# A change to a kernel

A Trainium2 kernel in Tile. Each change is traced through the code before it is run; then its result is given, and at the end why.

## The inputs

From the reference program:

~~~python
D_MODEL = 1024
BATCH = 1
SEQ = 256
DEPTH = 2
GRID_W = 64
CTX_LEN = 256
N_MIXERS = 3
NORM_EPS = 1e-6
ATTN_HEADS = 8
ATTN_KV_HEADS = 2
ATTN_HEAD_DIM = D_MODEL // ATTN_HEADS
ATTN_GROUP = ATTN_HEADS // ATTN_KV_HEADS
ROPE_THETA = 10000.0
Q_BLOCK = 128
S5_GROUP = 16
S5_GROUPS = D_MODEL // S5_GROUP
S5_STATE = 64
S5_CHUNK = 128
S5_DT_MIN = 1e-3
S5_DT_MAX = 1e-1
SSD_INNER = 2 * D_MODEL
SSD_HEAD_DIM = 64
SSD_HEADS = SSD_INNER // SSD_HEAD_DIM
SSD_GROUPS = 4
SSD_HEADS_PER_GROUP = SSD_HEADS // SSD_GROUPS
SSD_STATE = 128
SSD_CONV = 5
SSD_CHUNK = 128
SSD_CONV_CH = SSD_INNER + 2 * SSD_GROUPS * SSD_STATE
SSD_PROJ = SSD_INNER + SSD_CONV_CH + 2 * SSD_HEADS
SSD_DT_MIN = 1e-3
SSD_DT_MAX = 1e-1
MOE_GROUPS = 4
MOE_EXPERTS_PER_GROUP = 8
MOE_EXPERTS = MOE_GROUPS * MOE_EXPERTS_PER_GROUP
MOE_TOP_K = 2
MOE_HIDDEN = 256
kernel_name = 'hybrid_gqa_s5_ssd_hmoe_prefix_dit'
~~~

The reference program's inputs, by name, type and shape:

~~~text
x: float32 [1, 256, 1024]
c: float32 [1, 1024]
ctx: float32 [1, 256, 1024]
c_ctx: float32 [1024]
mod_w: float32 [2, 1024, 6144]
mod_b: float32 [2, 6144]
norm1_g: float32 [2, 1024]
norm2_g: float32 [2, 1024]
attn_w_qkv: float32 [1, 1024, 1536]
attn_q_gain: float32 [1, 128]
attn_k_gain: float32 [1, 128]
attn_w_o: float32 [1, 1024, 1024]
s5_a_re: float32 [1, 2, 64, 64]
s5_a_im: float32 [1, 2, 64, 64]
s5_log_dt: float32 [1, 2, 64]
s5_b_re: float32 [1, 2, 64, 64, 16]
s5_b_im: float32 [1, 2, 64, 64, 16]
s5_c_re: float32 [1, 2, 64, 16, 64]
s5_c_im: float32 [1, 2, 64, 16, 64]
s5_d: float32 [1, 1024]
s5_w_glu: float32 [1, 1024, 2048]
s5_b_glu: float32 [1, 2048]
ssd_w_in: float32 [0, 1024, 5184]
ssd_conv_w: float32 [0, 5, 3072]
ssd_conv_b: float32 [0, 3072]
ssd_dt_bias: float32 [0, 2, 32]
ssd_a_log: float32 [0, 2, 32]
ssd_d: float32 [0, 32]
ssd_norm_g: float32 [0, 2048]
ssd_w_out: float32 [0, 2048, 1024]
moe_w_group: float32 [2, 1024, 4]
moe_b_group: float32 [2, 4]
moe_w_router: float32 [2, 1024, 32]
moe_b_router: float32 [2, 32]
moe_w_gate: float32 [2, 32, 1024, 256]
moe_w_up: float32 [2, 32, 1024, 256]
moe_w_down: float32 [2, 32, 256, 1024]
~~~

## The kernel

This version passes the check below. Parts that the changes do not touch are left out, as marked.

~~~python
import math
from contextlib import ExitStack
import numpy as np
import concourse.bass as bass
import concourse.tile as tile
from concourse import mybir
F32 = mybir.dt.float32
BF = mybir.dt.bfloat16
I32 = mybir.dt.int32
AF = mybir.ActivationFunctionType
OP = mybir.AluOpType
AX = mybir.AxisListType
PSUM = bass.MemoryType.PSUM
DRAM = bass.MemoryType.DRAM
D = 1024
KT = 8
HD = 128
# ... lines 18 to 21 left out
class Core:
    def __init__(self, ctx, tc, a, ring_bufs):
        self.tc, self.nc, self.a, self.ctx = tc, tc.nc, a, ctx
        self.flip = 0
        nc = self.nc
        self.cp = ctx.enter_context(tc.tile_pool(name="const", bufs=1))
        self.ring = ctx.enter_context(tc.tile_pool(name="ring", bufs=ring_bufs))
        self.dp = ctx.enter_context(tc.tile_pool(name="dram", bufs=1, space=DRAM))
        cp = self.cp
        self.ident = cp.tile([128, 128], F32, name="ident")
        jp = cp.tile([128, 128], F32, name="jp")
        nc.gpsimd.iota(jp, pattern=[[1, 128]], base=0, channel_multiplier=-1,
                       allow_small_or_imprecise_dtypes=True)
        nc.vector.tensor_scalar(self.ident, jp, 0.0, None, op0=OP.is_equal)
        self.before = cp.tile([128, 128], BF, name="before")
        nc.vector.tensor_scalar(self.before, jp, 0.0, None, op0=OP.is_gt)
# ... lines 38 to 45 left out
    def fetch(self, src, n):
        t = self.ring.tile([128, SLOTF], F32, name="ring", tag="ring").rearrange("p (k n) -> p k n", k=n)
        self.nc.sync.dma_start(t, src)
        return t
    def evac(self, out, in_):
        self.flip ^= 1
        if self.flip:
            self.nc.vector.tensor_copy(out, in_)
        else:
            self.nc.scalar.activation(out, in_, AF.Copy)
class Mod:
    def __init__(self, core):
        self.core, self.psum = core, None
        nc, cp, a = core.nc, core.cp, core.a
        self.cT = cp.tile([128, KT, 32], F32, name="cT")
        nc.vector.memset(self.cT, 0.0)
        cc = cp.tile([128, 2, KT], F32, name="cc")
        nc.scalar.dma_start(cc[:, 0, :], a["c"].rearrange("o (p k) -> p (o k)", p=128))
        nc.scalar.dma_start(cc[:, 1, :], a["c_ctx"].rearrange("(p k) -> p k", p=128))
        nc.scalar.activation(self.cT[:, :, 0:2].rearrange("p k j -> p j k"), cc, AF.Silu)
        self.bank, self.tiles, self.sb = {}, {}, {}
        self.bias(0, 0)
    def load(self, i, ch):
        c = self.core
        for q in range(4):
            n = D * ch + 256 * q
            self.tiles[i, ch, q] = c.fetch(c.a["mod_w"][i].rearrange("(p k) n -> p k n", p=128)[:, :, n:n + 256], KT)
    def chunk(self, i, ch):
        c = self.core
        nc = c.nc
        b, half = ch // 2, ch % 2
        if half == 0:
            self.bank[i, b] = self.psum.tile([128, 512], F32, name="gv", tag="gv")
        for k in range(KT):
            for q in range(4):
                nc.tensor.matmul(self.bank[i, b][32 * q:32 * q + 32, 256 * half:256 * half + 256],
                                 self.cT[:, k, :], self.tiles[i, ch, q][:, k, :],
                                 start=(k == 0), stop=(k == KT - 1), skip_group_check=True)
        if half:
            mb = self.sb[i, b]
            nc.vector.tensor_add(mb, mb, self.bank[i, b])
            if b or i:
                for j in range(2):
                    dst = c.mv[i, j, 2048 * b:2048 * b + 2048].rearrange("(h q n) -> q h n", h=2, q=4)
                    nc.gpsimd.dma_start(dst, mb[j:j + 97:32, :].rearrange("q (h n) -> q h n", h=2))
            if (i, b) != (1, 2):
                self.bias(i + (b + 1) // 3, (b + 1) % 3)
    def bias(self, i, b):
# ... lines 94 to 101 left out
    def columns(self, i, g, name):
# ... lines 103 to 109 left out
        nc.vector.scalar_tensor_tensor(col[:, 1, :, 0:2], col[:, 1, :, 0:2], 1.0,
                                       gg[:, :, None].to_broadcast([128, KT, 2]), op0=OP.add, op1=OP.mult)
        return col
    def row(self, i, j, ch, out):
        c = self.core
        c.nc.gpsimd.dma_start(out, c.mv[i, j:j + 1, ch * D:ch * D + D].to_broadcast([128, D]))
def rstd(c, out, ss, n):
    nc = c.nc
    w = out.shape[1]
# ... lines 119 to 192 stand in the diff
                        nc.scalar.activation(uT[:, kk, s], p[:, s], AF.Identity, bias=col[:, 0, kk, j:j + 1],
                                             scale=col[:, 1, kk, j:j + 1])
                    else:
                        nc.vector.tensor_scalar(uT[:, kk, s], p[:, s], col[:, 1, kk, j:j + 1], col[:, 0, kk, j:j + 1],
# ... lines 197 to 203 stand in the diff
            i = 1 if b == 2 else 0
            acc = bank("acc")
# ... lines 206 to 220 stand in the diff
            else:
                s5 = sq.rearrange("p h (a s f) -> p h a s f", a=2, s=2)
                q5 = q.rearrange("p h (a s f) -> p h a s f", a=2, s=2)
                sn = tab[:, t - 2, 1, i, :].rearrange("p (a s f) -> p a s f", a=2, s=2)
                for w in range(2):
                    nc.vector.tensor_mul(s5[:, :, :, w, :], q5[:, :, :, 1 - w, :],
                                         sn[:, None, :, w, :].to_broadcast([128, n, 2, 32]))
                nc.vector.tensor_mul(q, q, tab[:, t - 2, 0, i:i + 1, :].to_broadcast([128, n, HD]))
                nc.vector.tensor_add(q, q, sq)
            rot[t, b] = q
        qT = {}
        def turn_k(t):
            p = bank("pt")
            for g in range(2):
# ... lines 235 to 241 stand in the diff
            c.evac(x, p.rearrange("p (h d) -> p h d", h=4))
            qT[t, g] = x
# ... lines 244 to 277 stand in the diff
        def out(t):
            j = 1 if t < 2 else 0
            acc = [bank("acc") for _ in range(2)]
            for h in range(8):
# ... lines 282 to 294 stand in the diff
        for n in range(12):
            if 0 <= n - 3 < 8:
                scores((n - 3) % 4, (n - 3) // 4)
# ... lines 298 to 317 stand in the diff
        self.c, self.layer, self.tiles_j, self.wk, self.ps = c, layer, tiles, wk, ps
        tiles = self.tiles = [n for n, _ in tiles]
        self.nt = nt = len(tiles)
        nc, a, i = c.nc, c.a, layer
        self.ts = c.dp.tile([128 * nt, D], F32, name=f"ts{i}")
        self.tab = c.dp.tile([ROUNDS * 2048, 1], I32, name=f"tab{i}")
        self.ys = c.dp.tile([2048, D], F32, name=f"ys{i}")
        self.wr = wk.tile([128, KT, 64], F32, name="wr")
# ... lines 326 to 331 left out
        fill = wk.tile([128, ROUNDS * 16], I32, name="fill")
# ... lines 333 to 335 left out
        self.st = wk.tile([128, 2], F32, name="st")
# ... lines 337 to 349 left out
        nc.gpsimd.iota(self.tok, pattern=[[128, nt]], base=0, channel_multiplier=1)
    def bank(self, tag, bufs):
        return self.ps.tile([128, 512], F32, name=tag, tag=tag, bufs=bufs)
# ... lines 353 to 364 left out
        c, nc, wk = self.c, self.c.nc, self.wk
        h = c.h[self.tiles[n]]
        shift, scale, _ = self.scale_rows(j)
        t = wk.tile([128, D], F32, name="t", tag="t4", bufs=4)
        nc.scalar.activation(t, h, AF.Square, accum_out=self.st[:, 0:1])
# ... lines 370 to 384 left out
        lg = wk.tile([128, 128], F32, name="lg", tag="lg")
# ... lines 386 to 390 left out
        c, nc, wk, nt = self.c, self.c.nc, self.wk, self.nt
        V = nc.vector
        def new(name, *shape, dt=F32):
            return wk.tile([128, *shape], dt, name=name)
# ... lines 395 to 409 left out
        V.tensor_reduce(gw, gx, axis=AX.X, op=OP.add)
# ... lines 411 to 415 left out
        V.tensor_reduce(em, el, axis=AX.X, op=OP.max)
        V.tensor_tensor(el, el, bc(em[:, :, None], nt, 8), op=OP.subtract)
        nc.scalar.activation(el, el, AF.Exp)
        V.tensor_reduce(esum, el, axis=AX.X, op=OP.add)
# ... lines 420 to 423 left out
        m2, o2 = first_max(el, self.pref8, 8, "b")
        self.w = w = new("w", 2, nt)
        den = new("den", nt)
        V.tensor_tensor(den, m1, m2, op=OP.add)
# ... lines 428 to 448 left out
        V.tensor_scalar(self.rounds, cnt, 63.0, None, op0=OP.add)
        V.tensor_scalar(self.rounds, self.rounds, 6, None, op0=OP.arith_shift_right)
# ... lines 451 to 461 left out
        inr, pi, rf = new("inr", 2, nt), new("pi", 2, nt, dt=I32), new("rf", 2, nt)
        V.tensor_scalar(inr, pe[:, 0], 64.0, None, op0=OP.is_lt)
        V.tensor_tensor(w, w, inr, op=OP.mult)
        V.tensor_copy(pi, pe[:, 0])
        V.tensor_scalar(pi, pi, 63, None, op0=OP.bitwise_and)
# ... lines 467 to 520 left out
    def weights(self, e, fetch=None):
        a, i = self.c.a, self.layer
        fetch = fetch or self.c.fetch
# ... lines 524 to 549 left out
    def overflow(self):
        c, nc, a, i, wk = self.c, self.c.nc, self.c.a, self.layer, self.wk
        V = nc.vector
        n = nc.values_load(self.rounds[0:1, 0:1], min_val=1, max_val=ROUNDS)
        with c.tc.For_i(1, n, 1) as r:
            with c.tc.For_i(0, NE, 1) as e:
# ... lines 556 to 567 left out
                for t, (n_, j) in enumerate(self.tiles_j):
                    sel = wk.tile([128, 128], F32, name="osel")
                    nc.gpsimd.iota(iota, pattern=[[1, 128]], base=128 * t, channel_multiplier=0,
                                   allow_small_or_imprecise_dtypes=True)
# ... lines 572 to 580 left out
    def combine(self, n, j):
        c, nc, wk = self.c, self.c.nc, self.wk
# ... lines 583 to 585 left out
        for k in range(2):
            t = wk.tile([128, D], F32, name="yg", tag="t4", bufs=4)
            nc.gpsimd.indirect_dma_start(
                out=t, out_offset=None, in_=self.ys,
                in_offset=bass.IndirectOffsetOnAxis(ap=self.yrow[:, k, n:n + 1], axis=0),
                bounds_check=2047, oob_is_err=False)
            y.append(t)
        nc.vector.tensor_scalar(y[0], y[0], self.w[:, 0, n:n + 1], None, op0=OP.mult)
        nc.vector.scalar_tensor_tensor(y[0], y[1], self.w[:, 1, n:n + 1], y[0], op0=OP.mult, op1=OP.add)
        nc.vector.tensor_mul(y[0], y[0], gate)
        nc.vector.tensor_add(h, h, y[0])
TWO_PI = 2.0 * math.pi
C1 = 6.28125
# ... lines 599 to 611 stand in the diff
        self.wd = dp.tile([n, 128, CH * 2 * 128], F32, name="s5w")
# ... lines 613 to 628 stand in the diff
            V.tensor_scalar(t, x, -87.0, None, op0=OP.is_gt)
            V.tensor_scalar(r, x, -87.0, 88.0, op0=OP.max, op1=OP.min)
            V.tensor_scalar(n, r, 1.0 / math.log(2.0), MAGIC, op0=OP.mult, op1=OP.add)
            V.tensor_scalar(n, n, MAGIC, None, op0=OP.subtract)
            for k in (LN2_HI, math.log(2.0) - LN2_HI):
                V.scalar_tensor_tensor(r, n, -k, r, op0=OP.mult, op1=OP.add)
            q = new("q")
            V.tensor_scalar(q, r, 1.0 / 40320.0, None, op0=OP.mult)
            for k in (5040.0, 720.0, 120.0, 24.0, 6.0, 2.0, 1.0):
                V.scalar_tensor_tensor(q, q, 1.0 / k, r, op0=OP.add, op1=OP.mult)
            V.tensor_scalar(n.bitcast(I32), n, 127.0, 8388608.0, op0=OP.add, op1=OP.mult)
            V.tensor_mul(n, n, t)
            if less1 is not None:
                V.tensor_mul(r, q, n)
                V.scalar_tensor_tensor(less1, n, -1.0, r, op0=OP.add, op1=OP.add)
            V.scalar_tensor_tensor(out, q, 1.0, n, op0=OP.add, op1=OP.mult)
# ... lines 645 to 661 stand in the diff
        V.tensor_scalar(cs, cm1, 1.0, None, op0=OP.add)
# ... lines 663 to 676 stand in the diff
        V.tensor_mul(coef[1], ab[1], are)
        V.tensor_mul(t, nr, aim)
# ... lines 679 to 685 stand in the diff
            V.tensor_copy(pw[i][:, 1], ab[i])
# ... lines 687 to 798 stand in the diff
        self.us = c.dp.tile([512, D], F32, name="s5u")
    def bank(self, tag, bufs):
        return self.ps.tile([128, 512], F32, name=tag, tag=tag, bufs=bufs)
    def t4(self, name):
        return self.wk.tile([128, D], F32, name=name, tag="t4", bufs=7)
    def inputs(self):
        c, nc, wk = self.c, self.c.nc, self.wk
        g = self.t4("g1")
# ... lines 807 to 814 left out
        st = wk.tile([128, 4, 2], F32, name="st")
        for t in range(4):
            shift, scale = rows[1 if t < 2 else 0]
# ... lines 818 to 829 left out
        blocks = self.us.rearrange("(b j) d -> b j d", j=8)
# ... lines 831 to 834 left out
    def load(self, n):
        c, nc, par = self.c, self.c.nc, self.par
        v = c.fetch(par.vd[n].rearrange("p (g n) -> p g n", g=CH), CH).rearrange("p g (i n) -> p g i n", i=2)
        w = c.fetch(par.wd[n].rearrange("p (g n) -> p g n", g=CH), CH).rearrange("p g (i n) -> p g i n", i=2)
        if n % 2 == 0:
            self.T = c.ring.tile([128, SLOTF], F32, name="ring", tag="ring").rearrange("p (g n) -> p g n", g=16)
            for j in range(8):
                o = 16 * (7 - j)
                nc.sync.dma_start(self.T[16 * j:16 * j + 16], par.kd[:, CH * n:CH * n + 16, o:o + 128])
        er = self.wk.tile([128, 3 * CH * 64], F32, name="er", tag="er", bufs=2)
        nc.sync.dma_start(er, par.ed[n])
        return v, w, self.T[:, CH * (n % 2):CH * (n % 2) + CH], er
    def first(self, n, L):
        c, nc, wk = self.c, self.c.nc, self.wk
        V, G = nc.vector, nc.gpsimd
        v, w, T, er = L
# ... lines 851 to 863 left out
        vp = [self.bank("v", 4) for _ in range(2)]
# ... lines 865 to 869 left out
        cs, sn = er[:, 0:512], er[:, 512:1024]
        t = [wk.tile([128, 512], F32, name=f"t{i}", tag=f"t{i}", bufs=2) for i in range(4)]
        V.tensor_tensor(t[0], vp[0], cs, op=OP.mult)
        V.tensor_tensor(t[1], vp[1], sn, op=OP.mult)
        G.tensor_tensor(t[0], t[0], t[1], op=OP.add)
        V.tensor_tensor(t[2], vp[1], cs, op=OP.mult)
        V.tensor_tensor(t[3], vp[0], sn, op=OP.mult)
        G.tensor_tensor(t[2], t[2], t[3], op=OP.subtract)
        rho = wk.tile([128, CH, 64], F32, name="rho", tag="rho", bufs=2)
# ... lines 879 to 887 left out
        R = [er[:, 1024 + 256 * i:1280 + 256 * i].rearrange("p (g k) -> p g k", g=CH) for i in range(2)]
# ... lines 889 to 910 left out
    def run(self):
        c, nc, wk = self.c, self.c.nc, self.wk
# ... lines 913 to 917 left out
        L, S = {}, {}
# ... lines 919 to 942 left out
        bias = [self.t4("bg") for _ in range(2)]
        for k in range(2):
            nc.gpsimd.dma_start(bias[k], c.a["s5_b_glu"][0:1, D * k:D * k + D].to_broadcast([128, D]))
        m2 = self.t4("m2")
        c.mod.row(1, 0, 2, m2)
        for cb in range(2):
            s = slice(512 * cb, 512 * cb + 512)
            for m in range(2):
# ... lines 951 to 958 left out
                for k in range(2):
                    nc.vector.tensor_add(t[k], o[k], bias[k][:, s])
                nc.scalar.activation(t[1], t[1], AF.Sigmoid)
                nc.vector.tensor_mul(t[0], t[0], t[1])
                nc.vector.tensor_mul(t[0], t[0], m2[:, s])
                h = c.h[2 + m][:, s]
                nc.vector.tensor_add(h, h, t[0])
# ... lines 966 to 990 stand in the diff
            for t in range(4):
                nc.sync.dma_start(a["h2"][128 * t:128 * t + 128], c.h[t])
            return
        with tc.tile_pool(name="s5", bufs=1) as wk, tc.tile_pool(name="s5_ps", bufs=1, space=PSUM) as ps:
            S5(c, par, wk, ps).run()
# ... lines 996 to 999 left out
        with tc.tile_pool(name="moe1", bufs=1) as wk, tc.tile_pool(name="moe1_ps", bufs=1, space=PSUM) as ps:
# ... lines 1001 to 1008 left out
    for n, (_, j) in enumerate(tiles):
# ... lines 1010 to 1013 left out
    for n, (_, j) in enumerate(tiles):
# ... lines 1015 to 1027 left out
    tab = np.stack([np.cos(ang), np.sin(ang) * sign]).astype(np.float32)
    tab = tab.reshape(2, 32, 8, HD).transpose(0, 2, 1, 3).reshape(2, 2, 128, HD)
    arrays["rope"] = np.ascontiguousarray(np.broadcast_to(tab.transpose(2, 1, 0, 3)[:, :, :, None], (128, 2, 2, 2, HD)))
    lane = lambda x: x[0].transpose(0, 2, 1).reshape(128, NG)
# ... lines 1032 to 1035 left out
    cm = [inputs[n][0].transpose(0, 3, 1, 2).reshape(128, NG, 16) for n in ("s5_c_re", "s5_c_im")]
# ... lines 1037 to 1051 left out
~~~

## The check

Each version is built for the chip and then run in the instruction-level simulator with its race detector on. The run must end, and the outputs must be finite and agree with the reference within bounds. A version can fail by a data race, a semaphore race, a deadlock, NaN or inf, wrong values, a read of memory that it has not written, or a refusal by the build. The simulator fills memory that was never written with NaN and refuses most reads of bytes that still belong to an earlier tile. Tile gives a tile its slot at its first write; tiles of one tag take their slots in the order in which the code first writes them, while other ready work may be reordered; a deadlock over slots is found when the kernel is built.

## Change 1, to the kernel above

~~~diff
--- before.py
+++ after.py
@@ -119,74 +119,94 @@
     v = c.small.tile([128, 16], F32, name="rs", tag="rs", bufs=3)[:, 0:w]
     nc.vector.tensor_scalar(v, ss, 1.0 / n, EPS, op0=OP.mult, op1=OP.add)
     nc.gpsimd.tensor_tensor(out, v, c.mhalf[:, 0:w], op=OP.pow)
-def attention(c, mod):
+class Steps:
+    def __init__(self, *gens):
+        self.gens = list(gens)
+    @property
+    def done(self):
+        return not self.gens
+    def __call__(self, n=1):
+        for _ in range(n):
+            while self.gens:
+                try:
+                    next(self.gens[0])
+                    break
+                except StopIteration:
+                    self.gens.pop(0)
+    def finish(self):
+        while not self.done:
+            self()
+def attention(c, mod, par):
     nc, tc, a = c.nc, c.tc, c.a
     with ExitStack() as ctx:
         wk = ctx.enter_context(tc.tile_pool(name="att", bufs=1))
+        pk = ctx.enter_context(tc.tile_pool(name="s5par", bufs=1, side="right"))
         ps = ctx.enter_context(tc.tile_pool(name="att_ps", bufs=1, space=PSUM))
+        early = ExitStack()
+        ek = early.enter_context(tc.tile_pool(name="early", bufs=1, side="right"))
         mod.psum = ps
-        BUFS = {"acc": 2, "sc": 3, "pt": 2}
+        BUFS = {"acc": 2, "sc": 2, "pt": 2, "kp": 1}
         def bank(tag):
             return ps.tile([128, 512], F32, name=tag, tag=tag, bufs=BUFS[tag])
-        def t4(name="t4"):
-            return wk.tile([128, D], F32, name=name, tag="t4", bufs=5)
-        mod.load(0, 0)
         lat = a["x"][0].rearrange("(b i) d -> i b d", i=8)
         for t in range(2):
             nc.sync.dma_start(c.h[t], a["ctx"][0, 128 * t:128 * t + 128])
         for t in range(2):
             for i in range(4):
                 nc.sync.dma_start(c.h[2 + t][32 * i:32 * i + 32], lat[4 * t + i])
-        mod.load(0, 1)
+        for ch in range(2):
+            mod.load(0, ch)
         w = a["attn_w_qkv"][0].rearrange("(p k) n -> p k n", p=128)
         wq = {}
         for n in (2, 0, 1):
             wq[n] = [c.fetch(w[:, 4 * s:4 * s + 4, 512 * n:512 * n + 512], 4) for s in range(2)]
-        for ch in range(2, 4):
-            mod.load(0, ch)
+        mod.load(0, 2)
         w = a["attn_w_o"][0].rearrange("(h p) n -> p h n", p=128)
         wo = [c.fetch(w[:, 2 * s:2 * s + 2], 2) for s in range(4)]
-        for ch in range(4, 6):
+        for ch in range(3, 6):
             mod.load(0, ch)
         for ch in range(6):
             mod.load(1, ch)
-        c.prefetch()
-        tab = wk.tile([128, 2, 2, 2, HD], F32, name="tab")
+        par.setup(pk, ek)
+        bg = Steps(par.phases(), par.work(lambda: bank("pt"), lambda: bank("kp")))
         gb = wk.tile([128, 2, HD], F32, name="gb")
         gs = wk.tile([128, 2, HD], F32, name="gs")
+        tab = wk.tile([128, 2, 2, 2, HD], F32, name="tab")
         for i, n in enumerate(("attn_q_gain", "attn_k_gain")):
             nc.scalar.dma_start(gb[:, i, :], a[n].to_broadcast([128, HD]))
         nc.scalar.dma_start(tab, a["rope"])
+        st = wk.tile([128, 4, 4], F32, name="st")
+        hn = wk.tile([128, KT, 512], F32, name="hn", tag="oT").rearrange("p (t k) n -> p t (k n)", t=4)
+        hr = []
+        for t in range(4):
+            x = hn[:, t]
+            nc.scalar.activation(x, c.h[t], AF.Square, accum_out=st[:, t, 0:1])
+            rstd(c, st[:, t, 1:2], st[:, t, 0:1], D)
+            nc.vector.tensor_scalar(x, c.h[t], st[:, t, 1:2], None, op0=OP.mult)
+            hr.append(x)
         nc.vector.tensor_scalar(gb[:, 0, :], gb[:, 0, :], HD ** -0.5, None, op0=OP.mult)
         g5 = gb.rearrange("p q (a s f) -> p (q a) s f", a=2, s=2)
         o5 = gs.rearrange("p q (a s f) -> p (q a) s f", a=2, s=2)
         for s in range(2):
             nc.vector.tensor_copy(o5[:, :, s, :], g5[:, :, 1 - s, :])
         for ti in range(2):
-            nc.vector.tensor_mul(tab[:, ti, 0], tab[:, ti, 0], gb)
-            nc.vector.tensor_mul(tab[:, ti, 1], tab[:, ti, 1], gs)
-        uT = wk.tile([128, KT, 512], F32, name="uT", tag="uo", bufs=2)
-        st = wk.tile([128, 4, 4], F32, name="st")
-        hr = []
-        for t in range(4):
-            x = t4("hr")
-            nc.scalar.activation(x, c.h[t], AF.Square, accum_out=st[:, t, 0:1])
-            rstd(c, st[:, t, 1:2], st[:, t, 0:1], D)
-            nc.vector.tensor_scalar(x, c.h[t], st[:, t, 1:2], None, op0=OP.mult)
-            hr.append(x)
+            nc.gpsimd.tensor_mul(tab[:, ti, 0], tab[:, ti, 0], gb)
+            nc.gpsimd.tensor_mul(tab[:, ti, 1], tab[:, ti, 1], gs)
+        bg(8)
         mod.chunk(0, 0)
+        uT = wk.tile([128, KT, 512], F32, name="uT", tag="uT")
         raw = []
         for k in range(KT):
-            if k == 6:
+            if k == 7:
                 mod.chunk(0, 1)
                 col = mod.columns(0, a["norm1_g"][0], "col0")
-            p = bank(("acc", "sc", "pt", "sc", "acc", "pt", "sc", "acc")[k])
+            p = bank(("acc", "sc", "pt", "sc", "acc", "pt", "kp", "acc")[k])
             raw.append(p)
             for t in range(4):
                 nc.tensor.transpose(p[:, 128 * t:128 * t + 128], hr[t][:, k::KT], c.ident)
-            if k < 6:
+            if k < 7:
                 continue
-            for kk in (range(7) if k == 6 else (7,)):
+            for kk in range(8):
                 p = raw[kk]
                 for j, s in ((1, slice(0, 256)), (0, slice(256, 512))):
                     if j:
@@ -197,7 +217,7 @@
                                                 op0=OP.mult, op1=OP.add)
         kT = wk.tile([128, 2, 512], F32, name="kT")
         vv = wk.tile([128, 4, 256], F32, name="vv")
-        oT = wk.tile([128, KT, 512], F32, name="oT", tag="uo", bufs=2)
+        oT = wk.tile([128, KT, 512], F32, name="oT", tag="oT")
         rot = {}
         def project(t, b):
             n = 2 if b == 2 else 4
@@ -206,15 +226,16 @@
             for k in range(KT):
                 nc.tensor.matmul(acc, uT[:, k, 128 * t:128 * t + 128], wq[b][k // 4][:, k % 4, :],
                                  start=(k == 0), stop=(k == KT - 1))
-            q = wk.tile([128, 4, HD], F32, name="qk", tag="qk", bufs=4)[:, 0:n]
+            q = wk.tile([128, 4, HD], F32, name="qk", tag="qk", bufs=3)[:, 0:n]
             sq = wk.tile([128, 4, HD], F32, name="sq", tag="sq", bufs=2)[:, 0:n]
             nr = wk.tile([128, 4], F32, name="nr", tag="nr", bufs=2)[:, 0:n]
+            nc.scalar.activation(sq.rearrange("p h d -> p (h d)"), acc[:, 0:128 * n], AF.Square)
             nc.scalar.activation(q.rearrange("p h d -> p (h d)"), acc[:, 0:128 * n], AF.Copy)
+            nc.vector.tensor_reduce(nr, sq, axis=AX.X, op=OP.add)
+            rstd(c, nr, nr, HD)
             if b == 2:
                 nc.vector.tensor_copy(vv[:, t, :], acc[:, 256:512])
-            nc.scalar.activation(sq.rearrange("p h d -> p (h d)"), acc[:, 0:128 * n], AF.Square)
-            nc.vector.tensor_reduce(nr, sq, axis=AX.X, op=OP.add)
-            rstd(c, nr, nr, HD)
+            bg(1)
             nc.vector.tensor_mul(q, q, nr[:, :, None].to_broadcast([128, n, HD]))
             if t < 2:
                 nc.vector.tensor_mul(q, q, gb[:, i:i + 1, :].to_broadcast([128, n, HD]))
@@ -235,7 +256,7 @@
                 nc.tensor.transpose(p[:, 128 * g:128 * g + 128], rot[t, 2][:, g, :], c.ident)
             c.evac(kT[:, :, 128 * t:128 * t + 128], p[:, 0:256].rearrange("p (h d) -> p h d", h=2))
         def turn_q(t, g):
-            x = wk.tile([128, 4, HD], F32, name="qT", tag="qT", bufs=3)
+            x = lk.tile([128, 4, HD], F32, name="qT", tag="qT", bufs=3)
             p = bank("pt")
             for h in range(4):
                 nc.tensor.transpose(p[:, 128 * h:128 * h + 128], rot[t, g][:, h, :], c.ident)
@@ -244,34 +265,41 @@
         P = {}
         def scores(t, g):
             nk = 256 if t < 2 else 512
-            mx = wk.tile([128, 4, 3], F32, name="mx", tag="mx", bufs=3)
+            mx = lk.tile([128, 4, 3], F32, name="mx", tag="mx", bufs=3)
             for h in range(4):
                 s = bank("sc")
                 nc.tensor.matmul(s[:, 0:nk], qT[t, g][:, h, :], kT[:, g, 0:nk], start=True, stop=True)
                 if h % 2 == 0:
-                    pr2 = t4("pr")
+                    pr2 = lk.tile([128, D], F32, name="pr", tag="pr", bufs=4)
                 pr = pr2[:, 512 * (h % 2):512 * (h % 2) + 512]
                 nc.vector.tensor_reduce(mx[:, h, 0:1], s[:, 0:nk], axis=AX.X, op=OP.max, negate=True)
                 nc.scalar.activation(pr[:, 0:nk], s[:, 0:nk], AF.Exp, bias=mx[:, h, 0:1], accum_out=mx[:, h, 1:2])
-                nc.vector.reciprocal(mx[:, h, 2:3], mx[:, h, 1:2])
+                P[t, g, h] = pr
+                bg(1)
+            nc.vector.reciprocal(mx[:, :, 2], mx[:, :, 1])
+            for h in range(4):
+                pr = P[t, g, h]
                 nc.vector.tensor_scalar(pr[:, 0:nk], pr[:, 0:nk], mx[:, h, 2:3], None, op0=OP.mult)
-                P[t, g, h] = pr
         def values(t, g):
             nk = 2 if t < 2 else 4
             pts = []
-            for kt in range(nk):
-                p = bank("pt")
-                for h in range(4):
-                    nc.tensor.transpose(p[:, 128 * h:128 * h + 128], P[t, g, h][:, 128 * kt:128 * kt + 128], c.ident)
-                x = wk.tile([128, 512], F32, name="pT", tag="pT", bufs=4)
-                c.evac(x, p)
-                pts.append(x)
-            o = bank("acc")
-            for kt in range(nk):
-                nc.tensor.matmul(o, vv[:, kt, 128 * g:128 * g + 128], pts[kt], start=(kt == 0), stop=(kt == nk - 1))
+            for kt in range(nk + 1):
+                if kt < nk:
+                    p = bank("pt")
+                    for h in range(4):
+                        nc.tensor.transpose(p[:, 128 * h:128 * h + 128], P[t, g, h][:, 128 * kt:128 * kt + 128], c.ident)
+                    x = lk.tile([128, 512], F32, name="pT", tag="pT", bufs=3)
+                    c.evac(x, p)
+                    pts.append(x)
+                if kt == 1:
+                    bg(1)
+                    o = bank("acc")
+                if kt:
+                    k = kt - 1
+                    nc.tensor.matmul(o, vv[:, k, 128 * g:128 * g + 128], pts[k], start=(k == 0), stop=(k == nk - 1))
             c.evac(oT[:, 4 * g:4 * g + 4, 128 * t:128 * t + 128], o.rearrange("p (h q) -> p h q", h=4))
         def rows():
-            m2 = wk.tile([128, 2, D], F32, name="m2", tag="uo", bufs=2)
+            m2 = wk.tile([128, KT, 512], F32, name="m2", tag="uT").rearrange("p (j q) n -> p j (q n)", j=4)
             for j in range(2):
                 mod.row(0, j, 2, m2[:, j, :])
             return m2
@@ -282,13 +310,22 @@
                 for n in range(2):
                     nc.tensor.matmul(acc[n], oT[:, h, 128 * t:128 * t + 128], wo[h // 2][:, h % 2, 512 * n:512 * n + 512],
                                      start=(h == 0), stop=(h == 7))
-            y = t4("y")
+                if h % 2:
+                    bg(1)
+            y = m2[:, 2 + t % 2]
             for n in range(2):
                 s = slice(512 * n, 512 * n + 512)
                 nc.vector.tensor_mul(y[:, s], acc[n], m2[:, j, s])
             nc.gpsimd.tensor_add(c.h[t], c.h[t], y)
         for t in range(4):
             project(t, 2)
+            if t:
+                turn_k(t - 1)
+            bg(2)
+        while len(bg.gens) > 1:
+            bg(1)
+        early.close()
+        lk = ctx.enter_context(tc.tile_pool(name="late", bufs=1, side="right", reuse_waits="tile"))
         fill = {8: [lambda: mod.chunk(0, 2)], 9: [lambda: mod.chunk(0, 3), lambda: out(0)],
                 10: [lambda: out(1)], 11: [lambda: mod.chunk(0, 4), lambda: out(2)]}
         m2 = None
@@ -298,20 +335,22 @@
             if n < 8:
                 project(n % 4, n // 4)
             if n == 0:
-                for t in range(4):
-                    turn_k(t)
+                turn_k(3)
             for f in fill.get(n, []):
                 f()
                 if n == 9 and m2 is None:
                     m2 = rows()
             if 0 <= n - 2 < 8:
                 turn_q((n - 2) % 4, (n - 2) // 4)
+            bg(2)
             if 0 <= n - 4 < 8:
                 values((n - 4) % 4, (n - 4) // 4)
+            bg(1)
         mod.chunk(0, 5)
         out(3)
         for ch in range(6):
             mod.chunk(1, ch)
+        bg.finish()
 ROUNDS = 8
 class Moe:
     def __init__(self, c, layer, tiles, wk, ps):
@@ -599,13 +638,14 @@
 C2 = float(np.float32(TWO_PI - C1))
 C3 = TWO_PI - C1 - C2
 PI_LO = 3.1415925
+HALF_LO = 0.49999997
 MAGIC = 12582912.0
 LN2_HI = 0.693359375
 NG = 64
 CH = 8
 class S5Params:
-    def __init__(self, c, wk, ps):
-        self.c, self.wk, self.ps = c, wk, ps
+    def __init__(self, c):
+        self.c = c
         dp = c.dp
         n = NG // CH
         self.vd = dp.tile([n, 128, CH * 2 * 128], F32, name="s5v")
@@ -613,16 +653,15 @@
         self.ed = dp.tile([n, 128, 3 * CH * 64], F32, name="s5e")
         self.kd = dp.tile([16, NG, 240], F32, name="s5k")
         self.rho8 = c.cp.tile([128, NG], F32, name="rho8")
-    def bank(self, tag, bufs):
-        return self.ps.tile([128, 512], F32, name=tag, tag=tag, bufs=bufs)
-    def setup(self):
-        c, nc, wk = self.c, self.c.nc, self.wk
+        self.lane = c.small.tile([128, 3, NG], F32, name="lane")
+        c.nc.scalar.dma_start(self.lane, c.a["s5_lane"])
+    def setup(self, wk, tmp):
+        self.wk, self.tmp = wk, tmp
+        c, nc = self.c, self.c.nc
         V, A = nc.vector, nc.scalar
-        p = wk.tile([128, 3, NG], F32, name="lane")
-        A.dma_start(p, c.a["s5_lane"])
-        are, aim, dt = p[:, 0], p[:, 1], p[:, 2]
-        def new(name):
-            return wk.tile([128, NG], F32, name=name, tag=name)
+        are, aim, dt = (self.lane[:, i] for i in range(3))
+        def new(name, pool=tmp):
+            return pool.tile([128, NG], F32, name=name, tag=name)
         x, r, n, t = new("x"), new("r"), new("n"), new("t")
         rho, sn, cs, em = new("rho"), new("sn"), new("cs"), new("em")
         def exp(x, out, less1=None):
@@ -645,17 +684,29 @@
         exp(dt, dt)
         V.tensor_mul(x, are, dt)
         exp(x, rho, em)
-        V.tensor_mul(self.rho8, rho, rho)
-        for _ in range(2):
-            V.tensor_mul(self.rho8, self.rho8, self.rho8)
         V.tensor_mul(r, aim, dt)
         V.tensor_scalar(n, r, 1.0 / TWO_PI, MAGIC, op0=OP.mult, op1=OP.add)
         V.tensor_scalar(n, n, MAGIC, None, op0=OP.subtract)
         for k in (C1, C2, C3):
             V.scalar_tensor_tensor(r, n, -k, r, op0=OP.mult, op1=OP.add)
+        self.t8 = t8 = [new("t8h"), new("t8l")]
+        V.tensor_scalar(t8[0], r, 8.0 / TWO_PI, MAGIC / 4096, op0=OP.mult, op1=OP.add)
+        V.tensor_scalar(t8[0], t8[0], MAGIC / 4096, None, op0=OP.subtract)
+        V.tensor_copy(t8[1], r)
+        for k in (C1, C2, C3):
+            V.scalar_tensor_tensor(t8[1], t8[0], -k / 8, t8[1], op0=OP.mult, op1=OP.add)
+        V.tensor_scalar(t8[1], t8[1], 8.0 / TWO_PI, None, op0=OP.mult)
         V.tensor_scalar(r, r, PI_LO, -PI_LO, op0=OP.min, op1=OP.max)
         A.activation(sn, r, AF.Sin)
         A.activation(cs, r, AF.Sin, scale=0.5)
+        V.tensor_mul(self.rho8, rho, rho)
+        for _ in range(2):
+            V.tensor_mul(self.rho8, self.rho8, self.rho8)
+        den = new("den")
+        V.tensor_mul(den, are, are)
+        V.tensor_mul(t, aim, aim)
+        V.tensor_add(den, den, t)
+        V.reciprocal(den, den)
         V.tensor_mul(cs, cs, cs)
         cm1 = new("cm1")
         V.tensor_scalar(cm1, cs, -2.0, None, op0=OP.mult)
@@ -663,14 +714,10 @@
         self.ab = ab = [new("abr"), new("abi")]
         V.tensor_mul(ab[0], rho, cs)
         V.tensor_mul(ab[1], rho, sn)
-        nr, den = new("nr"), new("den")
+        nr = new("nr")
         V.tensor_mul(nr, em, cs)
         V.tensor_add(nr, nr, cm1)
-        V.tensor_mul(den, are, are)
-        V.tensor_mul(t, aim, aim)
-        V.tensor_add(den, den, t)
-        V.reciprocal(den, den)
-        self.coef = coef = [new("cfr"), new("cfi")]
+        self.coef = coef = [new("cfr", wk), new("cfi", wk)]
         V.tensor_mul(coef[0], nr, are)
         V.tensor_mul(t, ab[1], aim)
         V.tensor_add(coef[0], coef[0], t)
@@ -679,7 +726,7 @@
         V.tensor_sub(coef[1], coef[1], t)
         for x in coef:
             V.tensor_mul(x, x, den)
-        pw = [wk.tile([128, 8, NG], F32, name=f"pw{i}") for i in range(2)]
+        pw = [tmp.tile([128, 8, NG], F32, name=f"pw{i}") for i in range(2)]
         V.memset(pw[0][:, 0], 1.0)
         V.memset(pw[1][:, 0], 0.0)
         for i in range(2):
@@ -687,112 +734,175 @@
         for lo, n in ((1, 1), (2, 2), (3, 4)):
             s, d = slice(1, 1 + n), slice(lo + 1, lo + 1 + n)
             b = [pw[i][:, lo:lo + 1].to_broadcast([128, n, NG]) for i in range(2)]
-            self.cmul(V, [pw[i][:, d] for i in range(2)], [pw[i][:, s] for i in range(2)], b, (n, NG))
-        self.P = P = [wk.tile([128, NG, 8], F32, name=f"P{i}") for i in range(2)]
+            y = [tmp.tile([128, 4, NG], F32, name=f"py{i}", tag=f"py{i}")[:, 0:n] for i in range(4)]
+            for k, (p, q) in enumerate(((0, 0), (1, 1), (0, 1), (1, 0))):
+                V.tensor_mul(y[k], pw[p][:, s], b[q])
+            V.tensor_sub(pw[0][:, d], y[0], y[1])
+            V.tensor_add(pw[1][:, d], y[2], y[3])
+        self.P = P = [wk.tile([128, NG, 8], F32, name=f"P{i}") for i in range(3)]
         for i in range(2):
             x = pw[i].rearrange("p m g -> p g m")
             V.tensor_copy(P[i][0:64], x[0:64])
             V.tensor_copy(P[i][64:128], x[64:128, :, ::-1])
-        self.e8 = e = [new("e8r"), new("e8i")]
-        V.tensor_copy(e[0], cs)
-        V.tensor_copy(e[1], sn)
-        for _ in range(3):
-            self.cmul(V, e, e, e, (NG,))
+        V.tensor_add(P[2], P[0], P[1])
         dm = self.dm = wk.tile([128, NG // 2, 16], F32, name="dm")
-        V.memset(dm, 0.0)
+        nc.gpsimd.memset(dm, 0.0)
         for q in range(2):
             src = c.a["s5_d"][0].rearrange("(g q c) -> q g c", q=2, c=16)[q:q + 1]
             A.dma_start(dm[64 * q:64 * q + 16], src.to_broadcast([16, NG // 2, 16]))
         V.tensor_mul(dm, dm, c.sel36[:, None, 0:16].to_broadcast([128, NG // 2, 16]))
         self.bd = [wk.tile([128, CH, 64], F32, name=f"bd{i}") for i in range(2)]
         for x in self.bd:
-            V.memset(x, 0.0)
-    def cmul(self, eng, out, x, y, shape, key="cm"):
-        n = int(np.prod(shape))
-        t = [self.wk.tile([128, 512], F32, name=f"{key}{i}", tag=f"{key}{i}") for i in range(4)]
-        v = []
-        for z in t:
-            z = z[:, 0:n]
-            if len(shape) == 2:
-                z = z.rearrange("p (a b) -> p a b", a=shape[0])
-            elif len(shape) == 3:
-                z = z.rearrange("p (a b c) -> p a b c", a=shape[0], b=shape[1])
-            v.append(z)
-        eng.tensor_tensor(v[0], x[0], y[0], op=OP.mult)
-        eng.tensor_tensor(v[1], x[1], y[1], op=OP.mult)
-        eng.tensor_tensor(v[2], x[0], y[1], op=OP.mult)
-        eng.tensor_tensor(v[3], x[1], y[0], op=OP.mult)
-        eng.tensor_tensor(out[0], v[0], v[1], op=OP.subtract)
-        eng.tensor_tensor(out[1], v[2], v[3], op=OP.add)
-    def phases(self, n):
+            nc.gpsimd.memset(x, 0.0)
+        self.kk = tmp.tile([128, 64], F32, name="kk")
+        nc.gpsimd.iota(self.kk, pattern=[[1, 64]], base=0, channel_multiplier=0, allow_small_or_imprecise_dtypes=True)
+        self.quarter = wk.tile([128, 1], F32, name="quarter")
+        nc.gpsimd.memset(self.quarter, math.pi / 2)
+    def phases(self):
+        c, nc, tmp = self.c, self.c.nc, self.tmp
+        V, A, G = nc.vector, nc.scalar, nc.gpsimd
+        m = CH // 2
+        for u in range(NG // m):
+            g = slice(m * u, m * u + m)
+            n, half = u // 2, u % 2
+            if half == 0:
+                e = tmp.tile([128, 3 * CH * 64], F32, name="er", tag="er", bufs=1)
+                E = [e[:, i * CH * 64:(i + 1) * CH * 64].rearrange("p (g k) -> p g k", g=CH) for i in range(2)]
+                o = 2 * CH * 64
+                R = [e[:, o + i * CH * 32:o + (i + 1) * CH * 32].rearrange("p (g k) -> p g k", g=CH) for i in range(2)]
+            h = slice(m * half, m * half + m)
+            x, y, z = (tmp.tile([128, m, 64], F32, name=f"ph{i}", tag=f"ph{i}", bufs=2) for i in range(3))
+            kk = self.kk[:, None, :].to_broadcast([128, m, 64])
+            t8 = [self.t8[i][:, g, None].to_broadcast([128, m, 64]) for i in range(2)]
+            V.tensor_tensor(x, kk, t8[0], op=OP.mult)
+            V.tensor_tensor(z, kk, t8[1], op=OP.mult)
+            V.tensor_scalar(y, x, MAGIC, MAGIC, op0=OP.add, op1=OP.subtract)
+            V.tensor_tensor(x, x, y, op=OP.subtract)
+            V.tensor_tensor(x, x, z, op=OP.add)
+            V.tensor_scalar(x, x, HALF_LO, -HALF_LO, op0=OP.min, op1=OP.max)
+            V.scalar_tensor_tensor(y, x, -1.0, x, op0=OP.mult, op1=OP.min)
+            A.activation(E[1][:, h], x, AF.Sin, scale=TWO_PI)
+            A.activation(E[0][:, h], y, AF.Sin, scale=TWO_PI, bias=self.quarter)
+            yield
+            if half:
+                g = slice(CH * n, CH * n + CH)
+                b = [self.ab[i][:, g, None].to_broadcast([128, CH, 32]) for i in range(2)]
+                x = [E[i][:, :, 31:63] for i in range(2)]
+                y = [tmp.tile([128, CH, 32], F32, name=f"py{i}", tag=f"py{i}") for i in range(2)]
+                G.tensor_tensor(R[0], x[0], b[0], op=OP.mult)
+                G.tensor_tensor(y[0], x[1], b[1], op=OP.mult)
+                G.tensor_tensor(R[0], R[0], y[0], op=OP.subtract)
+                yield
+                G.tensor_tensor(R[1], x[0], b[1], op=OP.mult)
+                G.tensor_tensor(y[1], x[1], b[0], op=OP.mult)
+                G.tensor_tensor(R[1], R[1], y[1], op=OP.add)
+                G.dma_start(self.ed[n], e)
+                yield
+    def operands(self, n):
         c, nc, wk = self.c, self.c.nc, self.wk
-        V = nc.gpsimd
+        V = nc.vector
         g = slice(CH * n, CH * n + CH)
-        t = wk.tile([128, 3 * CH * 64], F32, name="er", tag="er", bufs=1)
-        E = [t[:, i * CH * 64:(i + 1) * CH * 64].rearrange("p (g k) -> p g k", g=CH) for i in range(2)]
-        R = [t[:, 2 * CH * 64 + i * CH * 32:2 * CH * 64 + (i + 1) * CH * 32].rearrange("p (g k) -> p g k", g=CH)
-             for i in range(2)]
-        V.memset(E[0][:, :, 0:1], 1.0)
-        V.memset(E[1][:, :, 0:1], 0.0)
+        bc = self.bc.pop(n)
+        sh = [128, CH, 16]
+        cf = [self.coef[i][:, g, None].to_broadcast(sh) for i in range(2)]
+        s = wk.tile([128, 6, CH, 16], F32, name="ops", tag="ops", bufs=2)
+        y = [wk.tile(sh, F32, name=f"bt{i}", tag=f"bt{i}") for i in range(2)]
+        V.tensor_tensor(s[:, 0], bc[:, 0], cf[0], op=OP.mult)
+        V.tensor_tensor(y[0], bc[:, 1], cf[1], op=OP.mult)
+        V.tensor_tensor(s[:, 1], bc[:, 0], cf[1], op=OP.mult)
+        V.tensor_tensor(y[1], bc[:, 1], cf[0], op=OP.mult)
+        V.tensor_tensor(s[:, 4], bc[:, 2], bc[:, 3], op=OP.subtract)
+        V.tensor_tensor(s[:, 5], bc[:, 2], bc[:, 3], op=OP.add)
+        V.tensor_tensor(s[:, 0], s[:, 0], y[0], op=OP.subtract)
+        V.tensor_tensor(s[:, 1], s[:, 1], y[1], op=OP.add)
+        V.tensor_tensor(s[:, 2], s[:, 1], s[:, 0], op=OP.subtract)
+        V.tensor_tensor(s[:, 3], s[:, 0], s[:, 1], op=OP.add)
+        return bc, s
+    def blocks(self, s):
+        V = self.c.nc.vector
         for i in range(2):
-            V.tensor_copy(E[i][:, :, 1:2], self.e8[i][:, g, None])
-        for lo, m in ((1, 1), (2, 2), (4, 4), (8, 8), (16, 16), (32, 31)):
-            b = [E[i][:, :, lo:lo + 1].to_broadcast([128, CH, m]) for i in range(2)]
-            self.cmul(V, [E[i][:, :, lo + 1:lo + 1 + m] for i in range(2)],
-                      [E[i][:, :, 1:1 + m] for i in range(2)], b, (CH, m), "pm")
-        b = [self.ab[i][:, g, None].to_broadcast([128, CH, 32]) for i in range(2)]
-        self.cmul(V, R, [E[i][:, :, 31:63] for i in range(2)], b, (CH, 32), "pm")
-        nc.scalar.dma_start(self.ed[n], t)
-    def chunk(self, n):
+            V.tensor_copy(self.bd[i][0:64, :, 0:16], s[0:64, i])
+            V.tensor_copy(self.bd[i][64:128, :, 32:48], s[64:128, i])
+    def fetch(self, n):
+        bc = self.wk.tile([128, 4, CH, 16], F32, name="bc", tag="bc", bufs=2)
+        self.c.nc.gpsimd.dma_start(bc, self.c.a["s5_bc"][:, :, CH * n:CH * n + CH])
+        self.bc[n] = bc
+    def work(self, bank, kbank):
         c, nc, wk = self.c, self.c.nc, self.wk
-        V, G = nc.vector, nc.gpsimd
-        kp = self.bank("kp", 1)
-        kv = kp.rearrange("p (g n) -> p g n", g=CH // 2)
-        for half in range(2):
-            g0 = CH * n + 4 * half
-            g = slice(g0, g0 + 4)
-            bc = wk.tile([128, 4, 4, 16], F32, name="bc", tag="bc", bufs=2)
-            nc.scalar.dma_start(bc, c.a["s5_bc"][:, :, g])
-            bb = [wk.tile([128, 4, 16], F32, name=f"bb{i}", tag=f"bb{i}", bufs=2) for i in range(2)]
-            cf = [self.coef[i][:, g, None].to_broadcast([128, 4, 16]) for i in range(2)]
-            self.cmul(V, bb, [bc[:, 0], bc[:, 1]], cf, (4, 16))
-            for i in range(2):
-                d = self.bd[i][:, 4 * half:4 * half + 4]
-                V.tensor_copy(d[0:64, :, 0:16], bb[i][0:64])
-                V.tensor_copy(d[64:128, :, 32:48], bb[i][64:128])
-            sh = [128, 4, 8, 16]
-            vl = [wk.tile([128, 4, 8, 16], F32, name=f"vl{i}", tag=f"vl{i}", bufs=1) for i in range(2)]
-            self.cmul(V, vl, [self.P[i][:, g, ::-1][:, :, :, None].to_broadcast(sh) for i in range(2)],
-                      [bb[i][:, :, None, :].to_broadcast(sh) for i in range(2)], (4, 8, 16))
-            w = wk.tile([128, 4, 2, 128], F32, name="w", tag="w", bufs=2)
-            wv = [w[:, :, i, :].rearrange("p g (i c) -> p g i c", i=8) for i in range(2)]
-            self.cmul(G, wv, [self.P[i][:, g, :, None].to_broadcast(sh) for i in range(2)],
-                      [bc[:, 2 + i][:, :, None, :].to_broadcast(sh) for i in range(2)], (4, 8, 16), "pm")
-            G.tensor_scalar(w[:, :, 1, :], w[:, :, 1, :], -1.0, None, op0=OP.mult)
-            vt = wk.tile([128, 4, 2, 128], F32, name="vt", tag="vt", bufs=2)
-            for i in range(2):
-                p = self.bank("vp", 2)
-                for k in range(4):
-                    nc.tensor.transpose(p[:, 128 * k:128 * k + 128], vl[i][:, k].rearrange("p j c -> p (j c)"), c.ident)
-                nc.scalar.activation(vt[:, :, i, :], p.rearrange("p (g n) -> p g n", g=4), AF.Copy)
-            s = slice(1024 * half, 1024 * half + 1024)
-            nc.sync.dma_start(self.vd[n][:, s], vt.rearrange("p g i n -> p (g i n)"))
-            nc.sync.dma_start(self.wd[n][:, s], w.rearrange("p g i n -> p (g i n)"))
-            for k in range(4):
+        V, G, A = nc.vector, nc.gpsimd, nc.scalar
+        per = CH // 2
+        sh = [128, 2, 8, 16]
+        self.bc = {}
+        self.fetch(0)
+        yield
+        last = None
+        for u in range(NG // 2 + 1):
+            n = u // per
+            if u % per == 0 and u < NG // 2:
+                bc, s = self.operands(n)
+                if n + 1 < NG // CH:
+                    self.fetch(n + 1)
+                yield
+            if u < NG // 2:
+                g, lg = slice(2 * u, 2 * u + 2), slice(2 * (u % per), 2 * (u % per) + 2)
+                P = [x[:, g, ::-1][:, :, :, None].to_broadcast(sh) for x in self.P]
+                B = [s[:, i, lg][:, :, None, :].to_broadcast(sh) for i in (0, 2, 3)]
+                vl = wk.tile([128, 2, 2, 128], F32, name="vl", tag="vl", bufs=2)
+                v = [vl[:, i].rearrange("p g (i c) -> p g i c", i=8) for i in range(2)]
+                vt1 = wk.tile(sh, F32, name="v1", tag="v1")
+                V.tensor_tensor(vt1, B[0], P[2], op=OP.mult)
+                V.tensor_tensor(v[0], B[2], P[1], op=OP.mult)
+                V.tensor_tensor(v[1], B[1], P[0], op=OP.mult)
+                P = [x[:, g, :, None].to_broadcast(sh) for x in self.P]
+                C = [x[:, None, :].to_broadcast(sh) if 0 else x[:, :, None, :].to_broadcast(sh)
+                     for x in (bc[:, 2, lg], s[:, 4, lg], s[:, 5, lg])]
+                w = wk.tile([128, 2, 2, 128], F32, name="w", tag="w", bufs=2)
+                wv = [w[:, :, i].rearrange("p g (i c) -> p g i c", i=8) for i in range(2)]
+                wt1 = wk.tile(sh, F32, name="w1", tag="w1")
+                G.tensor_tensor(wt1, C[0], P[2], op=OP.mult)
+                G.tensor_tensor(wv[0], C[2], P[1], op=OP.mult)
+                G.tensor_tensor(wv[1], C[1], P[0], op=OP.mult)
+                yield
+                V.tensor_tensor(v[0], vt1, v[0], op=OP.subtract)
+                V.tensor_tensor(v[1], vt1, v[1], op=OP.add)
+                G.tensor_tensor(wv[0], wt1, wv[0], op=OP.subtract)
+                G.tensor_tensor(wv[1], wv[1], wt1, op=OP.subtract)
+            yield
+            if last is not None:
+                n1, k1, vl1, w1 = last
+                p = bank()
                 for i in range(2):
-                    q = k % 2
-                    nc.tensor.matmul(kv[64 * q:64 * q + 64, 2 * half + k // 2, :], self.bd[i][:, 4 * half + k, :],
-                                     w[:, k, i, :], start=(i == 0), stop=(i == 1), skip_group_check=True)
-        ks = wk.tile([128, CH // 2, 128], F32, name="ks", tag="ks", bufs=2)
-        V.tensor_copy(ks, kv)
-        for q in range(2):
-            f, b = 64 * q, 64 * q + 32
-            gq = slice(CH // 2 * n, CH // 2 * n + CH // 2)
-            V.tensor_tensor(ks[f:f + 16, :, 0:16], kv[b:b + 16, :, 112:128], ks[f:f + 16, :, 0:16], op=OP.add)
-            V.tensor_add(ks[f:f + 16, :, 0:16], ks[f:f + 16, :, 0:16], self.dm[f:f + 16, gq])
-            dst = self.kd.rearrange("c (g q) n -> c q g n", q=2)[:, q, gq]
-            nc.sync.dma_start(dst[:, :, 112:240], ks[f:f + 16])
-            nc.sync.dma_start(dst[:, :, 0:112], ks[b:b + 16, :, 0:112])
+                    for k in range(2):
+                        nc.tensor.transpose(p[:, 256 * k + 128 * i:256 * k + 128 * i + 128], vl1[:, i, k], c.ident)
+                vt = wk.tile([128, 512], F32, name="vt", tag="vt", bufs=2)
+                A.activation(vt, p, AF.Copy)
+                o = slice(512 * k1, 512 * k1 + 512)
+                A.dma_start(self.vd[n1][:, o], vt)
+                A.dma_start(self.wd[n1][:, o], w1.rearrange("p g i n -> p (g i n)"))
+                yield
+                if k1 == 0:
+                    kp = kbank()
+                    kv = kp.rearrange("p (g n) -> p g n", g=per)
+                    self.blocks(s1)
+                for q in range(2):
+                    for i in range(2):
+                        nc.tensor.matmul(kv[64 * q:64 * q + 64, k1], self.bd[i][:, 2 * k1 + q, :], w1[:, q, i, :],
+                                         start=(i == 0), stop=(i == 1), skip_group_check=True)
+                if k1 == per - 1:
+                    yield
+                    ks = wk.tile([128, per, 128], F32, name="ks", tag="ks")
+                    V.tensor_copy(ks, kv)
+                    gq = slice(per * n1, per * n1 + per)
+                    for q in range(2):
+                        f, b = 64 * q, 64 * q + 32
+                        V.tensor_tensor(ks[f:f + 16, :, 0:16], kv[b:b + 16, :, 112:128], ks[f:f + 16, :, 0:16], op=OP.add)
+                        V.tensor_add(ks[f:f + 16, :, 0:16], ks[f:f + 16, :, 0:16], self.dm[f:f + 16, gq])
+                        dst = self.kd.rearrange("c (g q) n -> c q g n", q=2)[:, q, gq]
+                        A.dma_start(dst[:, :, 112:240], ks[f:f + 16])
+                        A.dma_start(dst[:, :, 0:112], ks[b:b + 16, :, 0:112])
+                yield
+            if u < NG // 2:
+                last, s1 = (n, u % per, vl, w), s
 class S5:
     def __init__(self, c, par, wk, ps):
         self.c, self.par, self.wk, self.ps = c, par, wk, ps
@@ -966,25 +1076,19 @@
 def build(tc, a, dbg=()):
     with ExitStack() as ctx:
         ctx.enter_context(tc.manual_schedule())
-        c = Core(ctx, tc, a, 8)
+        c = Core(ctx, tc, a, 7)
         hp = ctx.enter_context(tc.tile_pool(name="h", bufs=1))
         c.small = ctx.enter_context(tc.tile_pool(name="small", bufs=2))
         nc = tc.nc
         c.h = [hp.tile([128, D], F32, name=f"h{t}") for t in range(4)]
         W = {}
-        c.prefetch = lambda: None
         c.mod = mod = Mod(c)
-        attention(c, mod)
+        par = S5Params(c)
+        attention(c, mod, par)
         if "h1" in dbg:
             for t in range(4):
                 nc.sync.dma_start(a["h1"][128 * t:128 * t + 128], c.h[t])
             return
-        with tc.tile_pool(name="s5par", bufs=1) as wk, tc.tile_pool(name="s5par_ps", bufs=1, space=PSUM) as ps:
-            par = S5Params(c, wk, ps)
-            par.setup()
-            for n in range(NG // CH):
-                par.phases(n)
-                par.chunk(n)
         with tc.tile_pool(name="moe", bufs=1) as wk, tc.tile_pool(name="moe_ps", bufs=1, space=PSUM) as ps:
             moe(c, 0, ((0, 1), (1, 1), (2, 0), (3, 0)), wk, ps)
         if "h2" in dbg:
~~~

### Trace

1. The diff, in its order.
   - `Steps` wraps generators. `attention` gains `par`, pools `s5par` and `early` (side right) and later `late`. `BUFS` becomes acc 2, sc 2, pt 2, kp 1, and `t4` goes.
   - The ring fetch order changes: `mod.load(0, 3)` moves after `wo`.
   - `hn` (tag `oT`) holds the normalised rows, `uT` has its own tag, and raw banks are evacuated only at `k == 7`.
   - `project`: `qk` bufs 4 to 3, and `bg(1)` added. `turn_k` moves into the first loop, except `turn_k(3)`, which stays at n == 0.
   - `scores` and `values` move to `lk`. `m2` uses tag `uT`, and `y` lives in it.
   - `S5Params`: `lane` goes to `small`, `phases` computes sines directly, and `work` uses three-product complex multiplies on two groups per step.
   - `build`: `Core(ctx, tc, a, 8)` becomes `Core(ctx, tc, a, 7)`, and the separate s5par block goes.

2. PSUM banks. acc 2 + sc 2 + pt 2 + kp 1 = 7, plus `gv` 1 = 8, the bank count the Trainium skill's PSUM page gives. At k = 7, `bank("acc")` is a third acc tile while `raw[0]` and `raw[4]` hold both slots. Does it lock? The readers of `raw[0]`, the Identity activations and `tensor_scalar`, need `col` and `uT` but not `raw[7]`. They run on ScalarE and VectorE, so they are ready work that can be placed before the transposes. `col` comes from `columns`, called before the bank is taken; its inner lines are left out. No cycle shows in the printed lines.

3. `hn` and `oT`. The shape [128, 8, 512] viewed with t = 4 gives [128, 4, 1024]. All four rows are written in place before the transposes read `hr[t][:, k::KT]`. `oT` is first written by `values(0, 0)` at n = 4, long after those transposes. Closed.

4. `qk` with 3 buffers. The kv projections are tiles 0 to 3. Tile 3 needs tile 0, which `turn_k(0)` released after `project(1, 2)`. Tile 4, `project(0, 0)`, needs tile 1, which `turn_k(1)` has read. For query trips, `project` at n needs the tile of trip n-3, turned at trip n-1. Closed.

5. `Steps` and pool lifetimes. `phases` yields 16 + 8·2 = 32 times. `bg(8)` and four times 3 make 20, and the `while len(bg.gens) > 1` loop drains the rest before `early.close()`. The call that exhausts `phases` falls through to the first step of `work`, which only fetches `bc` into `s5par`. `work` reads `coef`, `P`, `dm` and `bd`, all in `wk`, and nothing from `tmp`. No read of a closed pool.

6. The complex products. With `B` = br, bi-br, br+bi: `vt1` = br(Pr+Pi), and `vt1` minus (br+bi)Pi is brPr-biPi; adding (bi-br)Pr gives biPr+brPi. For `w`, (cr-ci)Pr minus cr(Pr+Pi) is -(ciPr+crPi), the old negated part. For `vt`, offset 256k+128i inside 512·k1 equals the old g, i, n order, and 4·512 = 2048 columns per n. `kv` index k1 with `bd[2*k1 + q]` matches the old k//2 and k%2. Values agree.

7. Phases. `MAGIC / 4096` = 3072, where fp32 spacing is 2^-12, so `t8[0]` is a multiple of 1/4096 and at most about 4; times 63 it fits 20 bits and is exact. The clamp keeps the sine argument below pi, and -|x| with bias pi/2 gives the cosine. `quarter` is memset in `setup`, before its read. Closed.

8. The ring, with 7 slots. Every `fetch` takes one tile of tag `ring`: four per `mod.load`, two per `wq[n]`, four for `wo`. First writes follow fetch order: ch0 (4), ch1 (4), wq2 (2), wq0 (2), wq1 (2), ch2 (4), wo (4), ch3 (4), and so on.
   - Start: ch0 takes 4 slots, ch1 q0 to q2 takes 3. Full.
   - `chunk(0, 0)` frees 4: ch1 q3, wq2 both, wq0 first.
   - `chunk(0, 1)` frees 4: wq0 second, wq1 both, ch2 q0. Live 2+2+2+1 = 7.
   - `project(t, 2)` for four t frees wq2: ch2 q1, q2.
   - n = 3 ends wq0: ch2 q3, wo[0].
   - n = 7 ends wq1: wo[1], wo[2].
   - n = 8, `chunk(0, 2)` frees 4: wo[3], ch3 q0, q1, q2. Live 4+3 = 7.
   The next first write is ch3 q3, with no free slot. What can free one?

9. The ch3 tiles: in `chunk`, `for k in range(KT)` is outside `for q in range(4)`. The tile of each q is read up to k = 7, and the queue reaches q = 3 already at k = 0. So `chunk(0, 3)` stops at its fourth matmul. Even if the other q groups ran on their own, is a reordering rescue plausible? TensorE matmuls start and complete in program order by the Trainium skill's TensorE page, so a built order that places q3's k = 0 matmul first holds the rest. This point depends on placement and needs a check against the other q tiles.

10. Refinement of step 9. If the scheduler could hoist the q = 0 group's eight matmuls ahead of q3's, a ch3 slot would come free. All four q matmuls write the one `gv` tile of `self.bank[0, 1]`, in disjoint quadrants. Tile tracks access to the same bank as ordered within one engine's queue, and the code's order is q3 at k = 0 before q0 at k = 1. The printed `manual_schedule()` also points to keeping written order per engine. A hoist is unlikely.

11. The other slots: each `wo[s]` is read in `out(0)` to `out(3)`, the last after `mod.chunk(0, 5)`. Could those run early? `out(0)` takes both acc banks, and their release needs `tensor_mul(y[:, s], acc[n], m2[:, j, s])`. `m2` comes from `mod.row(0, j, 2, ...)`, which reads `c.mv[0, j, 2048:3072]`. That row is written only in `chunk(0, 3)` under `if half:`. So `out(1)` to `out(3)` wait for `chunk(0, 3)`, which waits for ch3 q3, which waits for a `wo` slot. The cycle is closed: 4 + 4 = 8 tiles needed together, 7 slots.

12. The passing order as a count: ch2 and ch3 were fetched before `wo`, so the tightest set was `wo` 4 + ch4 4 = 8 tiles in 8 slots. The change cuts the ring to 7 and still holds `wo` across ch3, ch4 and ch5.

13. Weighing: the SBUF total cannot be formed, as constants are left out; the third acc tile closes through work on other engines. The ring cycle needs no timing coincidence and rests on printed counts. The forecast is a slot deadlock around `chunk(0, 3)`, found when the kernel is built.

Verdict before the run: it deadlocks (chance of passing: 7 in 100).

### Result

The version deadlocked.

~~~text
DeadlockException: Deadlock detected!
Tile ring_178 (needed by I-179, InstDMACopy from kernel.py::48) is waiting for a slot of tag 'ring' (without tag= or offset=, a tile's tag is its name) of pool 'ring' (bufs=7); all of that tag's slots are held by ring_164, ring_166, ring_168, ring_170, ring_172, ring_174, ring_176.
If the tiles on a line above must be live at the same time, raise bufs= for their tag or give some of them another tag.
  line 1152, in kernel: with tile.TileContext(nc) as tc:
~~~

## Trying a fix

Step 11 found it: ring_178 is likely ch3 q3, and ring_164 to ring_176 the four `wo` and three ch3 tiles filling bufs=7. Loading ch3 before `wo` cures that; `wo` with ch4 would again need 8, so `out(3)` must precede `chunk(0, 4)`.

~~~diff
--- before.py
+++ after.py
@@ -161,8 +161,9 @@
         for n in (2, 0, 1):
             wq[n] = [c.fetch(w[:, 4 * s:4 * s + 4, 512 * n:512 * n + 512], 4) for s in range(2)]
-        mod.load(0, 2)
+        for ch in range(2, 4):
+            mod.load(0, ch)
         w = a["attn_w_o"][0].rearrange("(h p) n -> p h n", p=128)
         wo = [c.fetch(w[:, 2 * s:2 * s + 2], 2) for s in range(4)]
-        for ch in range(3, 6):
+        for ch in range(4, 6):
             mod.load(0, ch)
         for ch in range(6):
@@ -328,5 +329,5 @@
         lk = ctx.enter_context(tc.tile_pool(name="late", bufs=1, side="right", reuse_waits="tile"))
         fill = {8: [lambda: mod.chunk(0, 2)], 9: [lambda: mod.chunk(0, 3), lambda: out(0)],
-                10: [lambda: out(1)], 11: [lambda: mod.chunk(0, 4), lambda: out(2)]}
+                10: [lambda: out(1)], 11: [lambda: out(2)]}
         m2 = None
         for n in range(12):
@@ -347,6 +348,7 @@
                 values((n - 4) % 4, (n - 4) // 4)
             bg(1)
-        mod.chunk(0, 5)
         out(3)
+        for ch in range(4, 6):
+            mod.chunk(0, ch)
         for ch in range(6):
             mod.chunk(1, ch)
~~~

After `chunk(0, 2)` the ring holds ch3 and three `wo` tiles, 7 in all; `chunk(0, 3)` frees four for the last `wo` and three ch4 tiles. The four `out` calls then free `wo`, so ch4 completes before `chunk(0, 4)`. No space is added. The risks are a later ring use in left-out lines that needs 8 slots, and an SBUF total or value fault that the deadlock hid. Chance of passing: 73 in 100.

The patched version passed the check.

The run confirms that this fetch order and this order of `out(3)` and `chunk(0, 4)` build and pass together in 7 slots; it was not run on a chip. No hunk was tested alone. The patch cures the fault and keeps the smaller ring. It gives up the fetch of `wo` ahead of chunk 3, the place of `mod.chunk(0, 4)` before `out(2)` and that of `mod.chunk(0, 5)` before `out(3)`. That the waiting tile belongs to chunk 3 rests on counts, since left-out lines fix the numbering.

## Why change 1 failed

Tiles of one ring take slots in fetch order, so a tile that the blocked consumer needs must not stand behind tiles that only a later, dependent consumer frees, unless the ring has slots for all of them together. The order comes from placing `wo` after only `mod.load(0, 2)`, and the shortage from `Core(ctx, tc, a, 7)`. Before the change, 8 slots and the fetch of chunks 2 and 3 before `wo` kept the lines safe.

On a chip. The build stops while the instructions are being ordered, so no program exists and nothing reaches a chip.

The trace in hindsight. The forecast was right. Steps 8 and 11 decided it: the count "Live 4+3 = 7" and the dependence through `m2` both hold. Step 10's "A hoist is unlikely" was a judgement about ordering; the result settles that no hoist rescued the build. Step 2 left its third `acc` tile partly to the unseen `columns`; the patched version keeps those lines and passed, so it does no harm there.

To carry over. When a change cuts a ring's slots or reorders its fetches, replay first writes against releases, and count the tiles that the blocked consumer needs together with those held until a later consumer that depends on it.
